# A change to a kernel

A Trainium2 kernel in raw Bass. Each change is traced through the code before it is run; then its result is given, and at the end why.

## The inputs

From the reference program:

~~~python
D_MODEL = 1024
BATCH = 1
SEQ = 512
DEPTH = 2
CHUNK = 64
N_MIXERS = 2
N_A = (DEPTH + 1) // 2
N_B = DEPTH // 2
D_RNN = D_MODEL
RG_BLOCKS = 4
RG_BW = D_RNN // RG_BLOCKS
CONV_W = 4
RG_C = 8.0
SB_HEADS = 16
SB_HEAD_DIM = D_MODEL // SB_HEADS
Q_BLOCK = 128
D_FF = int(math.ceil(8 * D_MODEL / 3 / 256) * 256)
RMS_EPS = 1e-6
GRID_W = 64
HEAD_DIM = 64
BLOCK = 128
A_HEADS = 8
A_KV = 2
B_HEADS = 8
B_KV = 2
WINDOW = 128
C_HEADS = 16
NA_ROWS = 8
NA_COLS = 16
MEM_LEN = 256
M_HEADS = 4
M_HEAD_DIM = 128
MEM_W = M_HEADS * M_HEAD_DIM
REL_BUCKETS = 32
REL_MAX_DIST = 128
ROPE_THETA = 10000.0
EPS = 1e-6
MIX_EVEN = A_HEADS * HEAD_DIM + B_HEADS * HEAD_DIM + MEM_W
MIX_ODD = C_HEADS * HEAD_DIM + MEM_W
SPLIT_EVEN = [A_HEADS * HEAD_DIM, A_KV * HEAD_DIM, A_KV * HEAD_DIM,
              B_HEADS * HEAD_DIM, B_KV * HEAD_DIM, B_KV * HEAD_DIM,
              MEM_W, MIX_EVEN]
IN_EVEN = sum(SPLIT_EVEN)
IN_ODD = sum(SPLIT_ODD)
N_EVEN = (DEPTH + 1) // 2
def setup_inputs(seed=0):
    out = dict(first_inputs(seed))
    for name, value in second_inputs(seed + 1).items():
        if name != "x":
            out[name + "_2"] = value
    return out
def setup_inputs(seed=0):
    import zlib
    import numpy as np
    out = dict(_drawn_inputs(seed))
    spreads = {}
    factors = {'norm_mix_g': 3.058,
     'norm_ffn_g': 2.798,
     'a_b_r': 8.0,
     'a_b_i': 8.0,
     'final_g': 2.829,
     'norm_gain_2': 5.211,
     'mem_norm_gain_2': 8.0,
     'q_norm_a_2': 8.0,
     'k_norm_a_2': 8.0,
     'sink_b_2': 8.0,
     'rel_bias_2': 3.503}
    for name, (base, spread) in spreads.items():
        noise = np.random.default_rng([zlib.crc32(name.encode()), seed]).standard_normal(out[name].shape)
        drawn = base * np.exp(spread * noise) if base else spread * noise
        out[name] = __import__('jax').numpy.asarray(drawn.astype(out[name].dtype))
    for name, factor in factors.items():
        out[name] = (out[name] * factor).astype(out[name].dtype)
    return out
~~~

## The kernel

This version passes the check below. Parts that the changes do not touch are left out, as marked.

~~~python
import math
from contextlib import ExitStack
import numpy as np
import concourse.bass as bass
from concourse import mybir
ACT = mybir.ActivationFunctionType
ALU = mybir.AluOpType
AX = mybir.AxisListType
F32 = mybir.dt.float32
F32R = mybir.dt.float32r
P = 128
S = 512
D = 1024
KD = D // P
# ... lines 15 to 17 left out
DH = 64
MEM = 256
# ... lines 20 to 25 left out
BW = 384
# ... lines 27 to 47 left out
def wait(eng, sem, value):
    if not isinstance(value, int) or value > 0:
        eng.wait_ge(sem, value)
STICK, GQA, WIN, MEMA, NBR = "stick", "gqa", "win", "mem", "nbr"
SEGS = [("stick", STICK, 8), ("gqa", GQA, 4), ("win", WIN, 4), ("mem0", MEMA, 2), ("nbr", NBR, 8), ("mem1", MEMA, 2)]
STEP0, OUT0, IN0, NRM0 = {}, {}, {}, {}
_g = _o = _i = _r = 0
for _s, _kind, _n in SEGS:
    STEP0[_s], OUT0[_s], IN0[_s], NRM0[_s] = _g, _o, _i, _r
# ... lines 57 to 61 left out
Y0 = {"rg": 0, "ffn0": 8, "sb": 30, "ffn1": 38, "even": 60, "odd": 72}
X0 = {n: 8 * i for i, n in enumerate(("rg_out", "down0a", "down0b", "sb_out", "down1a", "down1b", "even_out", "odd_out"))}
NORMS = {n: i for i, n in enumerate(("mem", "mix0", "ffn0", "mix1", "ffn1", "final", "even", "odd", "final2"))}
SQUARES = {n: 8 * (i if i < NORMS["even"] else i - 1) for n, i in NORMS.items()}
ROOTS = {n: max(0, MEM // P + (S // P) * (i - 1)) for n, i in NORMS.items()}
SPLITS = {n: 8 * i for i, n in enumerate(("mem", "mix0", "ffn0", "mix1", "ffn1", "even", "odd"))}
# ... lines 68 to 74 left out
def key_chunks(kind, b):
    if kind == STICK:
        return list(range(b + 1))
    if kind == GQA:
        return list(range(4))
# ... lines 80 to 85 stand in the diff
def program(nc, a):
    with ExitStack() as ctx:
        def sb(name, shape, dt=F32):
            return ctx.enter_context(nc.sbuf_tensor(name, shape, dt))
        def sem(name):
# ... lines 91 to 104 left out
        sq = sb("sq", [P, 2, S])
# ... lines 106 to 113 left out
        ht = sb("ht", [P, 2, S])
# ... lines 115 to 118 left out
        stat = sb("stat", [P, 5, 8])
        scr = sb("scr", [P, 12864])
        blk_mean, swap, below = consts[:, 0, :], consts[:, 1, :], consts[:, 2, :]
        def part(off, n, w):
            return scr[:, off:off + n * w].rearrange("p (n w) -> p n w", n=n)
        memX, memV, memO = part(0, KD, MEM), part(2048, 2, MEM), part(2560, 4, MEM)
        memHh = Yh[:, 8:12, :].rearrange("p a b -> p (a b)").rearrange("p (m s) -> p m s", s=MEM)
        memHl = Yl[:, 8:12, :].rearrange("p a b -> p (a b)").rearrange("p (m s) -> p m s", s=MEM)
        xp, xc, gr, gi = part(0, 2, 516), part(1032, 2, S), part(2056, 2, S), part(3080, 2, S)
        ga, gt, ge, hs, yr = part(4104, 2, S), part(5128, 2, S), part(6152, 2, S), part(7176, 2, S), part(8200, 2, S)
        wri = scr[:, 9224:10248].rearrange("p (g k n) -> p g k n", g=2, k=2)
        a2, lt = part(10248, 2, S), part(11272, 8, 8)
        QT, KT, VT, Vn = part(0, 2, S), part(1024, 2, S), part(2048, 2, S), part(3072, 2, S)
        Pb = part(4096, 4, S)
        PT = part(6144, 2, 4 * S)
        KT2 = part(10240, 2, S)
        ropes = part(11264, 2, S)
        rope_c, rope_s = ropes[:, 0, :], ropes[:, 1, :]
        beta, keep = part(10240, 2, S), part(11264, 2, S)
# ... lines 138 to 144 stand in the diff
        yt, xr = acc, gx
        ps = [ctx.enter_context(nc.psum_tensor(f"ps{i}", [P, S], F32)) for i in range(8)]
        d_memk, d_memv = dram("d_memk", (2, P, 4, MEM)), dram("d_memv", (2, P, 2, S))
        d_rel = dram("d_rel", (8, S))
        w_in = [sem("w_in0"), sem("w_in1")]
# ... lines 150 to 154 left out
        sq_ok, acc_ok = sem("sq_ok"), sem("acc_ok")
# ... lines 156 to 168 left out
        t_s, t_nm, t_e, t_p, t_t, t_pt = (sem(n) for n in ("t_s", "t_nm", "t_e", "t_p", "t_t", "t_pt"))
        t_in, t_nr = sem("t_in"), sem("t_nr")
        t_av = sem("t_av")
        v_tp, v_ok = sem("v_tp"), sem("v_ok")
        sb_ok, yt_ok = sem("sb_ok"), sem("yt_ok")
# ... lines 174 to 178 left out
        em_ok = sem("em_ok")
# ... lines 180 to 182 left out
        def v_col(name, i=0):
            return vec[:, VEC[name] + i:VEC[name] + i + 1]
        @block.sync
        def _(sp):
            def load(u, slot, src):
                wait(sp, w_lo, u - 1)
# ... lines 189 to 207 left out
        def _(pool):
# ... lines 209 to 226 left out
            pool.wait_ge(t_p, STEP0["gqa"])
            pool.wait_ge(t_av, STEP0["gqa"] // 4)
# ... lines 229 to 235 left out
            for i in range(4):
                if i >= 2:
                    pool.wait_ge(sb_ok, 8 * (i - 1))
                for h in range(2):
                    row = bass.AP(d_rel.tensor, (2 * i + h) * S, [[1, P], [1, BW]])
                    pool.dma_start(Ew[:, 2 * (i % 2) + h, :], row).then_inc(ew_in[i % 2], 16)
            def load_mem(layer, seg, n_v):
                pool.wait_ge(t_s, STEP0[seg])
# ... lines 244 to 246 left out
                pool.dma_start(memKa, d_memk[layer]).then_inc(m_in, 16)
                pool.dma_start(memVa, d_memv[layer]).then_inc(m_in, 16)
            load_mem(0, "win", 8 + 8 + 2)
            def load_bias(head, hp):
                for r in range(8):
# ... lines 252 to 279 stand in the diff
            def products(slot, bank, k, kc, rh, rl, n, first_k=0):
                hi, lo = Wh[:, slot, k * P:(k + 1) * P], Wl[:, slot, k * P:(k + 1) * P]
                pe.matmul(bank[:, 0:n], hi, rh[:, k, :], start=(k == 0), stop=False)
                pe.matmul(bank[:, 0:n], hi, rl[:, k, :], start=False, stop=False)
                return pe.matmul(bank[:, 0:n], lo, rh[:, k, :], start=False, stop=(k == kc - 1))
            def unit(u, slot, bank, kc=KD, rh=Hh, rl=Hl, n=S, ready=None, after=None):
                pe.wait_ge(w_lo, u + 1)
                for k in range(kc):
                    if ready:
                        pe.wait_ge(ready[0], ready[1] + k + 1)
                    mm = products(slot, bank, k, kc, rh, rl, n)
                    if k == kc - 1:
                        mm.then_inc(w_used, 1)
# ... lines 293 to 297 left out
            def mean_square(name, n=S, later=False):
                pe.wait_ge(acc_ok, SQUARES[name] + 8)
                if NORMS[name] == 0:
                    pe.wait_ge(c_in, 6 * 16)
                for c in range(n // P):
                    mm = pe.matmul(ps[6][:, c:c + 1], acc[:, c * P:(c + 1) * P], ones[:, 0:1], start=True, stop=True)
                mm.then_inc(ms_ok, 1)
                if not later:
                    spread(name, n)
            def spread(name, n=S, diag=rstd, bank=ps[6]):
                for c in range(n // P):
                    pe.wait_ge(rs_ok, ROOTS[name] + c + 1)
                    mm = pe.matmul(bank[:, c * P:(c + 1) * P], ones[:, :], diag[:, c * P:(c + 1) * P],
                                   start=True, stop=True)
                mm.then_inc(bc_ok, 1)
            def out_proj(name, kc, ybase):
                u0, x0 = UNIT0[name], X0[name]
                wait(pe, x_ok, x0)
                for m in range(2):
                    unit(u0 + m, m, ps[4 + m], kc, Yh, Yl, ready=(y_ok, ybase) if m == 0 else None)
                with pe.Fori(1, 4) as it:
                    for m in range(2):
                        pe.wait_ge(x_ok, 2 * it + (x0 + m - 1))
                        unit(2 * it + (u0 + m), m, ps[4 + m], kc, Yh, Yl)
            def ffn_in(name, chunks, p0, ready):
                u0 = UNIT0[name]
                def chunk(c, par):
                    wait(pe, s_prod, c + (p0 - 1))
# ... lines 326 to 329 left out
                else:
                    wait(pe, s_prod, p0 - 1)
                    first_units(u0, (ps[0], ps[2]), ready)
                chunk(1, 1)
                with pe.Fori(1, chunks // 2) as it:
                    for par in range(2):
                        chunk(2 * it + par, par)
            def transpose_v(vt, n):
                for c in range(n):
# ... lines 339 to 367 stand in the diff
            def values(g, par, h, o):
                pe.wait_ge(t_pt, g + 1)
                wait(pe, yt_ok, o)
                m = 2 * par + h
                for c in range(2):
                    mm = pe.matmul(ps[6][:, :], memVa[:, c, m * P:(m + 1) * P], PT[:, h, c * S:(c + 1) * S],
                                   start=(c == 0), stop=(c == 1), skip_group_check=True)
                mm.then_inc(t_av, 1)
            def values_pair(kind, g, par, o, grp, v_need):
                pe.wait_ge(t_pt, g + 1)
                pe.wait_ge(v_ok, v_need)
                wait(pe, yt_ok, o)
                for c in range(4):
                    q0, q1 = query_range(kind, c)
                    for h in range(2):
                        vb, off = {STICK: (par, h), NBR: (par, h), GQA: (0, grp), WIN: (1, grp)}[kind]
                        mm = pe.matmul(ps[6][64 * h:64 * h + 64, q0:q1],
                                       Vn[:, vb, c * P + 64 * off:c * P + 64 * off + 64], PT[:, h, c * S + q0:c * S + q1],
                                       start=(c == 0), stop=(c == 3), skip_group_check=True)
                        if c == 3:
                            mm.then_inc(t_av, 1)
            def pump(j, nu, u0, t0, slot0):
                for x in range(j * nu, (j + 1) * nu):
# ... lines 391 to 394 left out
                    mm = products((slot0 + q) % 2, ps[(slot0 + q) % 2], k, KD, Hh, Hl, S)
                    if k == 7:
                        mm.then_inc(w_used, 1)
# ... lines 398 to 405 left out
            for i in range(2, 16):
                wait(pe, taken, i - 3)
                unit(i, i % 2, ps[i % 4], KD, memHh, memHl, MEM)
                if i % 8 > 4 or i == 8:
                    nv = i - 5 if i <= 8 else i - 9
                    pe.wait_ge(taken, i)
                    wait(pe, v_ok, nv)
# ... lines 413 to 421 left out
            for n in range(RB):
                for q in range(4):
                    if q < 2:
                        wait(pe, xe_ok, 2 * n + q - 1)
                    else:
                        wait(pe, gs_ok, 2 * n + q - 3)
# ... lines 428 to 432 left out
                wait(pe, ri_ok, 4 * n)
                if n == 0:
                    pe.wait_ge(v_ok, 8)
                for t in range(4):
                    for k in range(2):
                        mm = pe.matmul(ps[4 + t][:, :], wri[:, t // 2, k, (t % 2) * P:(t % 2 + 1) * P], xc[:, k, :],
                                       start=(k == 0), stop=(k == 1))
                    mm.then_inc(ri_mm, 1)
# ... lines 441 to 449 left out
            def pairs8(seg, kind, name, nu, nv0):
                g0, o0, ub, tb = STEP0[seg], OUT0[seg], UNIT0[name], TAKEN0[name]
# ... lines 452 to 454 left out
                def pair(i, par, first, last):
                    n_pump = (0 if kind == STICK else 1) if last else nu
                    for j in range(8):
# ... lines 458 to 461 left out
                        if j == 1:
                            pe.wait_ge(taken, nu * i + (tb + 3))
                            wait(pe, v_ok, i + nv0)
# ... lines 465 to 472 left out
                with pe.Fori(0, 3) as it:
                    pair(2 * it + 1, 1, False, False)
                    pair(2 * it + 2, 0, False, False)
                pair(7, 1, False, True)
                g = g0 + 64
# ... lines 478 to 480 left out
            def mem_heads(seg, name, first_q):
                plain_units(name, first_q, 4)
                pe.wait_ge(taken, TAKEN0[name] + first_q + 4)
                pe.wait_ge(m_in, 32 * (1 if seg == "mem0" else 2))
                g0 = STEP0[seg]
# ... lines 486 to 492 stand in the diff
                            turn(MEMA, g - 2, (j - 2) % 8)
                        if j in (2, 6) and g - 3 >= g0:
                            hd = 2 * i + (j - 6) // 4
                            values(g - 3, hd // 2, hd % 2, OUT0[seg] + hd)
                turn(MEMA, g0 + 14, 6)
                turn(MEMA, g0 + 15, 7)
                values(g0 + 15, 1, 1, OUT0[seg] + 3)
            pairs8("stick", STICK, "sb_qkv", 3, 8)
            out_proj("sb_out", KD, Y0["sb"])
            ffn(1)
            def two_mean_squares():
                mean_square("final", later=True)
                pe.wait_ge(acc2_ok, KD)
                for c in range(4):
                    mm = pe.matmul(ps[7][:, c:c + 1], sg[:, c * P:(c + 1) * P], ones[:, 0:1], start=True, stop=True)
                mm.then_inc(ms_ok, 1)
            ub, tb = UNIT0["even_in"], TAKEN0["even_in"]
            def head_mean(n):
                pe.wait_ge(qs_ok, n)
                for c in range(4):
                    mm = pe.matmul(ps[7][:, 2 * c:2 * c + 2], sq[:, 0, c * P:(c + 1) * P], blk_mean[:, 0:P:DH],
                                   start=True, stop=True)
                mm.then_inc(qa_ms, 1)
            def head_spread(r):
                pe.wait_ge(qa_rs, r + 1)
                for c in range(4):
                    mm = pe.matmul(ps[7][:, c * P:(c + 1) * P], rstd[:, c * P:(c + 1) * P], ident[:, :],
                                   start=True, stop=True)
                mm.then_inc(qa_bc, 1)
            def swap_halves(r):
                pe.wait_ge(qa_qn, r + 1)
                pe.matmul(ps[7][:, :], swap, ht[:, 0, :], start=True, stop=True).then_inc(qa_sw, 1)
# ... lines 525 to 582 left out
        def _(act):
            def split(u, slot, kc):
# ... lines 585 to 587 left out
                wait(act, w_used, u - 1)
                act.activation(Wh[:, slot, 0:kc * P], Wr[:, slot, 0:kc * P], ACT.Copy).then_inc(w_hi, 1)
            def square(norm, m, src, n=S):
                wait(act, acc_ok, SQUARES[norm] + m - 1)
                act.activation(sq[:, m % 2, 0:n], src, ACT.Square).then_inc(sq_ok, 1)
# ... lines 593 to 596 left out
            def row_scale(norm, dst=rt, bank=ps[6], n=S):
                act.wait_ge(bc_ok, NORMS[norm] + 1)
                act.activation(dst[:, 0:n], bank[:, 0:n], ACT.Copy).then_inc(r_ok, 1)
            def chunk_hi(dst, src, gain):
                act.activation(dst, src, ACT.Copy, scale=gain).then_inc(hh_ok, 1)
            def out_proj(name, norm):
                u0, x0 = UNIT0[name], X0[name]
                for m in range(KD):
# ... lines 605 to 607 left out
                    if norm:
# ... lines 609 to 615 left out
                        if norm == "final":
                            wait(act, acc2_ok, m - 1)
                            act.activation(ht[:, m % 2, :], X[:, m, :], ACT.Square, scale=v_col("final", m)).then_inc(sg2_ok, 1)
            def ffn_in(name, chunks, p0, ybase, begun=False):
                u0 = UNIT0[name]
                def body(c, par, kc0, kc1):
                    split(2 * c + u0, 0, kc0)
                    act.wait_ge(s_gate, c + p0)
                    act.activation(sq[:, par, :], sq[:, par, :], ACT.Silu).then_inc(s_silu, 1)
                    split(2 * c + (u0 + 1), 1, kc1)
                    act.wait_ge(s_prod, c + p0)
                    act.activation(Yh[:, c - 1, :], ht[:, par, :], ACT.Copy).then_inc(yh_ok, 1)
                body(1, 0, 0 if begun else KD, KD)
                with act.Fori(1, chunks // 2) as it:
                    for par in range(2):
                        body(2 * it + par, 1 - par, KD, KD)
                body(chunks, 1, kc_of(u0 + 2 * chunks), kc_of(u0 + 2 * chunks + 1))
            def ffn(layer, norm):
                p0, y0 = 22 * layer, Y0[f"ffn{layer}"]
                root(f"ffn{layer}")
                split(UNIT0[f"gu{layer}a"] + 2, 0, KD)
                row_scale(f"ffn{layer}")
                ffn_in(f"gu{layer}a", FFA, p0, y0, True)
                out_proj(f"down{layer}a", None)
# ... lines 640 to 646 stand in the diff
                    wait(act, t_p, g - 1)
                    act.activation(beta[:, j % 2, 0:width], bank[:, 0:width], ACT.Sigmoid, scale=DH ** -0.5)
                    act.activation(keep[:, j % 2, 0:width], bank[:, 0:width], ACT.Sigmoid, scale=-DH ** -0.5)\
                        .then_inc(t_e, 1)
# ... lines 651 to 657 stand in the diff
                else:
                    wait(act, t_t, g - 3)
                    act.activation(Pb[:, x, 0:width], bank[:, 0:width], ACT.Exp, bias=stat[:, 1, j:j + 1],
# ... lines 661 to 670 stand in the diff
                act.activation(Yh[:, chunk, :], yt[:, :], ACT.Copy).then_inc(yh_ok, 1)
            def copy_v(nv, par):
                act.wait_ge(v_tp, nv)
                act.activation(Vn[:, par, :], ps[7][:, :], ACT.Copy).then_inc(v_ok, 1)
            split(0, 0, KD)
# ... lines 676 to 678 left out
            for m in range(KD):
                chunk_hi(memHh[:, m, :], memX[:, m, :], v_col("memg", m))
                square("mem", m, memX[:, m, :], MEM)
            root("mem", MEM)
            split(2, 0, KD)
            row_scale("mem", rm, n=MEM)
            def store_v(i):
                act.wait_ge(v_tp, (i - 3) if i < 8 else (i - 7))
                wait(act, m_st[i % 4], 16 * (i // 4))
                act.activation(memO[:, i % 4, :], ps[7][:, 0:MEM], ACT.Copy).then_inc(v_ok, 1)
# ... lines 689 to 705 left out
            act.activation(lt[:, 1, :], lt[:, 0, :], ACT.Exp, scale=-1.0).then_inc(lam_e, 1)
# ... lines 707 to 713 left out
            def rg_decay(n):
                act.wait_ge(ri_ok, 4 * n + 4)
                act.wait_ge(lam_ok, 2)
                for q in range(2):
                    act.activation(ga[:, q, :], gr[:, q, :], ACT.Exp, scale=lt[:, 6, 2 * n + q:2 * n + q + 1]).then_inc(a_ok, 1)
# ... lines 719 to 723 left out
            for n in range(RB):
# ... lines 725 to 734 left out
                for t in range(4):
                    act.wait_ge(ri_mm, 4 * n + t + 1)
                    act.activation((gr, gi)[t // 2][:, t % 2, :], ps[4 + t][:, :], ACT.Sigmoid,
                                   bias=v_col(("b_r", "b_i")[t // 2], 2 * n + t % 2)).then_inc(ri_ok, 1)
# ... lines 739 to 742 left out
            def take(tag, t, o=0):
                if tag == "gate":
                    act.wait_ge(taken, t)
                    wait(act, yt_ok, o)
                    act.activation(sg[:, :], gx[:, :], ACT.Tanh).then_inc(th_ok, 1)
                elif tag in ("ka", "qa"):
                    act.wait_ge(taken, t)
                    act.activation(sq[:, 0, :], sq[:, 1, :], ACT.Square).then_inc(qs_ok, 1)
            def pairs8(seg, kind, name, nu, nv0, tags, y0):
                g0, o0, ub, tb = STEP0[seg], OUT0[seg], UNIT0[name], TAKEN0[name]
                norm = "mix1" if kind == STICK else "odd"
# ... lines 754 to 756 left out
                split(ub + 3, 1, KD)
                def pair(i, par, first, last):
                    n_pump = (0 if kind == STICK else 1) if last else nu
                    for j in range(8):
                        g = 8 * i + (g0 + j)
# ... lines 762 to 769 stand in the diff
                        if j == 3 and not first:
                            y_hi(i + (o0 - 1), i - 1)
                        if last and kind == STICK and j == 0:
                            split(ub + 25, 1, KD)
                        for q in range(n_pump):
# ... lines 775 to 780 left out
                with act.Fori(0, 3) as it:
                    pair(2 * it + 1, 1, False, False)
                    pair(2 * it + 2, 0, False, False)
                pair(7, 1, False, True)
                g = g0 + 64
                copy_t(kind, g - 2, 6)
                copy_t(kind, g - 1, 7)
            def mem_heads(seg, name, first_q, y0):
                g0, o0 = STEP0[seg], OUT0[seg]
# ... lines 790 to 794 left out
                for i in range(2):
                    for j in range(8):
                        g = g0 + 8 * i + j
                        exps(MEMA, g, j)
                        if g - 2 >= g0:
                            jj = (j - 2) % 8
                            if jj % 4 == 0:
                                act.wait_ge(t_av, (g - 2) // 4 - 1)
# ... lines 803 to 824 left out
            def head_root(r):
                act.wait_ge(qa_ms, r + 1)
                act.activation(root_col[:, 0, :], ps[7][:, 0:8], ACT.Sqrt, bias=v_col("eps")).then_inc(qa_std, 1)
            ub, tb = UNIT0["even_in"], TAKEN0["even_in"]
            split(ub + 2, 0, KD)
            row_scale("final", bank=ps[7])
# ... lines 831 to 836 left out
            for i in range(8):
                kind = GQA if i < 4 else WIN
                first, nu = EVEN_PUMP[i]
                o = OUT0["gqa"] + i
                for j in range(8):
                    g = STEP0["gqa"] + 8 * i + j
# ... lines 843 to 850 stand in the diff
                    if i == 4 and j == 1:
                        copy_v(18, 1)
                    if i < 3 and j == 4:
                        head_root(i + 2)
                    if j == 3 and i > 0:
# ... lines 856 to 862 left out
            g = STEP0["mem0"]
            copy_t(WIN, g - 2, 6)
            copy_t(WIN, g - 1, 7)
# ... lines 866 to 868 left out
            out_proj("even_out", "odd")
# ... lines 870 to 876 left out
        def _(dve):
# ... lines 878 to 883 left out
            def add_square(norm, m, n=S):
                base = SQUARES[norm] + m
                dve.wait_ge(sq_ok, base + 1)
                if m == 0:
                    dve.tensor_copy(acc[:, 0:n], sq[:, 0, 0:n]).then_inc(acc_ok, 1)
                else:
                    dve.wait_ge(acc_ok, base)
                    dve.tensor_tensor(acc[:, 0:n], acc[:, 0:n], sq[:, m % 2, 0:n], ALU.add).then_inc(acc_ok, 1)
            def add_scaled(m):
                dve.wait_ge(sg2_ok, m + 1)
                if m == 0:
                    dve.tensor_copy(sg[:, :], ht[:, 0, :]).then_inc(acc2_ok, 1)
                else:
                    dve.wait_ge(acc2_ok, m)
                    dve.tensor_tensor(sg[:, :], sg[:, :], ht[:, m % 2, :], ALU.add).then_inc(acc2_ok, 1)
# ... lines 899 to 905 left out
            def chunk_lo(dst, src, gain, hi, count):
                dve.wait_ge(hh_ok, count)
                dve.scalar_tensor_tensor(dst, src, gain, hi.bitcast(F32), ALU.mult, ALU.subtract).then_inc(h_ok, 1)
# ... lines 909 to 922 left out
            def out_proj(name, nrm):
                u0, x0 = UNIT0[name], X0[name]
                for m in range(KD):
                    dve.wait_ge(w_used, u0 + m + 1)
                    if name in DOWNS:
                        wait(dve, x_ok, x0 + m)
# ... lines 929 to 936 left out
            def ffn_in(name, chunks, p0, y0, begun=False):
                u0 = UNIT0[name]
                def body(c, par, kc0, kc1):
                    dve.wait_ge(w_used, 2 * c + (u0 - 1))
                    dve.tensor_tensor(sq[:, par, :], ps[par][:, :], rt[:, :], ALU.mult).then_inc(s_gate, 1)
# ... lines 942 to 944 left out
                    wait(dve, y_ok, c + (y0 - 2))
                    dve.tensor_tensor(ht[:, par, :], sq[:, par, :], ps[2 + par][:, :], ALU.mult).then_inc(s_prod, 1)
                    split(2 * c + (u0 + 1), 1, kc1)
                    dve.wait_ge(yh_ok, c + y0)
                    dve.tensor_tensor(Yl[:, c - 1, :], ht[:, par, :], Yh[:, c - 1, :].bitcast(F32), ALU.subtract)\
                        .then_inc(y_ok, 1)
                body(1, 0, 0 if begun else KD, KD)
                with dve.Fori(1, chunks // 2) as it:
                    for par in range(2):
                        body(2 * it + par, 1 - par, KD, KD)
                body(chunks, 1, kc_of(u0 + 2 * chunks), kc_of(u0 + 2 * chunks + 1))
            def ffn(layer, nrm):
                p0, y0 = 22 * layer, Y0[f"ffn{layer}"]
                inverse_root(f"ffn{layer}")
                split(UNIT0[f"gu{layer}a"] + 2, 0, KD)
                dve.wait_ge(r_ok, SCALES[f"ffn{layer}"])
                ffn_in(f"gu{layer}a", FFA, p0, y0, True)
# ... lines 962 to 969 stand in the diff
                if kind == STICK:
                    dve.wait_ge(t_e, g + 1)
                    dve.tensor_tensor(beta[:, j % 2, w - P:w], beta[:, j % 2, w - P:w], below, ALU.mult).then_inc(t_in, 1)
                    wait(dve, t_p, g)
                    dve.tensor_tensor_scan(rest[:, S - w:S][:, ::-1], keep[:, j % 2, 0:w][:, ::-1],
                                           tri_free[:, S - w:S][:, ::-1], 1.0, ALU.mult, ALU.max).then_inc(t_in, 1)
                    wait(dve, t_t, g - 3)
                    dve.wait_ge(t_in, inner + 2)
                    dve.tensor_tensor(Pb[:, x, 0:w], beta[:, j % 2, 0:w], rest[:, S - w + 1:S + 1], ALU.mult).then_inc(t_p, 1)
                    return
                dve.wait_ge(t_s, g + 1)
                src = bank[:, 0:w]
                if kind in (WIN, NBR):
                    wait(dve, t_t, g - 3)
# ... lines 984 to 1001 stand in the diff
                dve.tensor_scalar(stat[:, 1, j:j + 1], stat[:, 0, j:j + 1], -scale, None, ALU.mult).then_inc(t_nm, 1)
# ... lines 1003 to 1009 stand in the diff
                if kind == WIN:
                    dve.tensor_tensor(stat[:, 2, j:j + 1], stat[:, 2, j:j + 1], stat[:, 4, j:j + 1], ALU.add).then_inc(t_nr, 1)
                    dve.wait_ge(t_nr, inner + 1)
                dve.reciprocal(stat[:, 3, j:j + 1], stat[:, 2, j:j + 1]).then_inc(t_nr, 1)
                dve.wait_ge(t_nr, inner + n_in)
                dve.tensor_scalar(Pb[:, j % 4, 0:w], Pb[:, j % 4, 0:w], stat[:, 3, j:j + 1], None, ALU.mult).then_inc(t_p, 1)
            def mixed(kind, heads_done, gate_t, y_done):
                dve.wait_ge(t_av, heads_done)
                wait(dve, y_ok, y_done)
# ... lines 1019 to 1022 left out
                if kind == NBR:
# ... lines 1024 to 1026 left out
                elif kind == WIN:
# ... lines 1028 to 1048 left out
            for i in range(16):
                dve.wait_ge(w_used, i + 1)
                if i % 8 < 4:
                    wait(dve, m_st[i % 4], 16 * (i // 4))
                    dve.tensor_tensor(memO[:, i % 4, :], ps[i % 4][:, 0:MEM], rm[:, :], ALU.mult).then_inc(taken, 1)
                else:
                    wait(dve, v_tp, i - 5 if i < 8 else i - 9)
                    dve.tensor_tensor(memV[:, i % 2, :], ps[i % 4][:, 0:MEM], rm[:, :], ALU.mult).then_inc(taken, 1)
# ... lines 1057 to 1089 left out
            def conv(n, q):
# ... lines 1091 to 1093 left out
                wait(dve, ri_mm, 4 * n)
# ... lines 1095 to 1108 left out
            def rg_scan(n):
# ... lines 1110 to 1113 left out
                wait(dve, yr_ok, 2 * n)
                wait(dve, y_ok, 2 * n)
# ... lines 1116 to 1120 left out
            for n in range(RB):
# ... lines 1122 to 1126 left out
                for q in range(2):
                    dve.wait_ge(w_used, u0 + 4 * n + q + 3)
                    wait(dve, yr_ok, 2 * n)
# ... lines 1130 to 1140 left out
            def take(tag, u, slot, par=0, prior=0):
                dve.wait_ge(w_used, u + 1)
                bank = ps[slot][:, :]
                if tag == "gate":
                    wait(dve, sg_ok, prior)
                    dve.scalar_tensor_tensor(gx[:, :], bank, 0.5, rt[:, :], ALU.mult, ALU.mult).then_inc(taken, 1)
                elif tag in ("q", "k", "v"):
                    dst = {"q": QT, "k": KT, "v": VT}[tag][:, par, :]
                    dve.tensor_tensor(dst, bank, rt[:, :], ALU.mult).then_inc(taken, 1)
# ... lines 1150 to 1162 left out
                elif tag == "kb":
                    for grp in range(2):
                        rows = slice(64 * grp, 64 * grp + 64)
                        for h in range(2):
                            ins = dve.tensor_tensor(KT2[64 * h:64 * h + 64, grp, :], ps[slot][rows, :], rt[rows, :], ALU.mult)
                    ins.then_inc(taken, 1)
                elif tag in ("ka", "qa"):
                    wait(dve, qa_qn, prior)
                    dve.tensor_tensor(sq[:, 1, :], bank, rt[:, :], ALU.mult).then_inc(taken, 1)
            def pairs8(seg, kind, name, nu, y0, tags):
                g0, o0, ub, tb = STEP0[seg], OUT0[seg], UNIT0[name], TAKEN0[name]
                norm = "mix1" if kind == STICK else "odd"
# ... lines 1175 to 1177 left out
                take(tags[0], ub, 0)
                take(tags[1], ub + 1, 1)
                split(ub + 3, 1, KD)
                take(tags[2], ub + 2, 0)
                def pair(i, par, first, last):
# ... lines 1183 to 1191 stand in the diff
                            mixed(kind, 2 * i + g0 // 4, None if kind == STICK else nu * i + (tb + 3), i + (y0 - 1))
                        if j == 4 and not first:
                            y_lo(i - 1, i + y0)
                        if last and kind == STICK and j == 0:
                            split(ub + 25, 1, KD)
# ... lines 1197 to 1203 left out
                with dve.Fori(0, 3) as it:
                    pair(2 * it + 1, 1, False, False)
                    pair(2 * it + 2, 0, False, False)
                pair(7, 1, False, True)
                after_exp(seg, kind, g0 + 63, 7)
            def mem_heads(seg, name, first_q, y0):
                g0, o0, ub = STEP0[seg], OUT0[seg], UNIT0[name]
                for q in range(4):
                    u = ub + first_q + q
                    dve.wait_ge(w_used, u + 1)
                    dve.tensor_tensor((QT, KT2)[q // 2][:, q % 2, :], ps[u % 2][:, :], rt[:, :], ALU.mult).then_inc(taken, 1)
# ... lines 1215 to 1270 left out
            def normalize(r, gain):
                dve.wait_ge(qa_bc, r + 1)
                dve.scalar_tensor_tensor(ht[:, 0, :], sq[:, 1, :], v_col(gain), ps[7][:, :], ALU.mult, ALU.mult).then_inc(qa_qn, 1)
            def rotate(r, par):
# ... lines 1275 to 1277 left out
                dve.tensor_tensor(ht[:, 1, :], ht[:, 0, :], rope_c, ALU.mult).then_inc(qa_t, 1)
# ... lines 1279 to 1281 left out
                if r:
                    dve.tensor_tensor(QT[:, par, :], ht[:, 1, :], rstd[:, :], ALU.add).then_inc(q_ok, 1)
# ... lines 1284 to 1308 left out
            for i in range(8):
                kind = GQA if i < 4 else WIN
                seg = kind
# ... lines 1312 to 1352 left out
def tables():
# ... lines 1354 to 1377 left out
    for g, lo, hi in ((0, 16, 48), (1, 0, 48), (3, 0, 32)):
        cq = 16 * g + 15 - (np.arange(P) % 16)[:, None]
        ck = 16 * g + np.arange(lo, hi)[None, :] - 16
        cs = np.clip(cq - 8, 0, 48)
# ... lines 1382 to 1384 left out
def kernel(**inputs):
# ... lines 1386 to 1403 left out
    odd = [0, 8, 16]
# ... lines 1405 to 1445 left out
~~~

## The check

Each version is built for the chip and then run in the instruction-level simulator with its race detector on. The run must end, and the outputs must be finite and agree with the reference within bounds. A version can fail by a data race, a semaphore race, a deadlock, NaN or inf, wrong values, a read of memory that it has not written, or a refusal by the build. The simulator fills memory that was never written with NaN and refuses most reads of bytes that still belong to an earlier tile. The race detector takes semaphore waits and drains, with what follows from them, as order. Queue order serves between TensorE's matmuls and transposes, except in the row-tile case below; on another engine it does not order a compute instruction's write after an earlier compute instruction's read, whatever the distance. It also counts as data races, when nothing orders them, two engines on one PSUM bank and 32-partition quadrant, reads included; two matmuls from different row tiles of one tiling mode into one bank and quadrant; and two Pool instructions in which different Q7 cores both read or both write the same 16 partitions, the cores being counted from each operand's start partition. A wait on an engine's compute instruction covers its earlier compute instructions. Most reads of SBUF or PSUM bytes last written under another tensor's name are refused, padding included.

## Change 1, to the kernel above

~~~diff
--- before.py
+++ after.py
@@ -80,6 +80,8 @@
     if kind == MEMA:
         return [0, 1]
     return [c for c in (b - 1, b, b + 1) if 0 <= c < 4]
+def head_block(kind, j):
+    return (j // 4, j % 4) if kind == MEMA else (j % 2, j // 2)
 def query_range(kind, c):
     blocks = [b for b in range(4) if c in key_chunks(kind, b)]
     return blocks[0] * P, (blocks[-1] + 1) * P
@@ -138,7 +140,9 @@
         rest = scr[:, 12288:12288 + S + 1]
         Ew = part(11264, 4, BW)
         En = part(10240, 2, BW)
-        Em = part(10240 + 2 * BW, 2, 8 * 112)
+        Em0 = part(10240 + 2 * BW, 2, 8 * 112)
+        Em = [[Em0[:, 0, :], Em0[:, 1, :]], [sq.rearrange("p a b -> p (a b)")[:, 0:8 * 112],
+                                             ht.rearrange("p a b -> p (a b)")[:, 0:8 * 112]]]
         memKa, memVa = part(1024, 4, MEM), part(2048, 2, S)
         onehot, rel = PT[0:32, 0, 0:S], PT[0:32, 0, S:S + 8]
         band, relv = PT[0:8, 0, 2 * S:3 * S], PT[0:8, 0, 3 * S:4 * S]
@@ -252,28 +256,33 @@
                     rows = bass.AP(a["rpb"].tensor, head * (15 * RPW) + r * RPW, [[1, 16], [RPW, 8], [1, 48]])
                     pool.dma_start(En[16 * r:16 * r + 16, hp, :].rearrange("p (k c) -> p k c", k=8), rows)\
                         .then_inc(en_in[hp], 16)
-            def mask_bias(i, hp):
+            def mask_bias(i, hp, par):
                 pool.wait_ge(en_in[hp], 128 * i + 128)
-                pool.wait_ge(sb_ok, 8 * i + (28 + 4 * hp))
+                pool.wait_ge(sb_ok, 8 * i + (23 + hp))
                 e3 = En[:, hp, :].rearrange("p (k c) -> p k c", k=8)
                 for lo, hi, off in ((16, 48, 0), (0, 48, 32), (0, 32, 80)):
                     w = hi - lo
                     n = w // 16
-                    pool.tensor_tensor(Em[:, hp, 8 * off:8 * (off + w)].rearrange("p (n k c) -> p n k c", n=n, k=8),
+                    pool.tensor_tensor(Em[par][hp][:, 8 * off:8 * (off + w)].rearrange("p (n k c) -> p n k c", n=n, k=8),
                                        e3[:, :, lo:hi].rearrange("p k (n c) -> p n k c", n=n),
                                        nmask[:, off:off + w].rearrange("p (n c) -> p n c", n=n).unsqueeze(2)
                                        .to_broadcast([P, n, 8, 16]), ALU.add).then_inc(em_ok, 1)
+            def next_bias(i, par):
+                for hp in range(2):
+                    pool.wait_ge(em_ok, 6 * i + (3 * hp - 3))
+                    load_bias(2 * i + hp, hp)
+                    mask_bias(i, hp, par)
             pool.wait_ge(sb_ok, 32)
             pool.wait_ge(t_s, STEP0["nbr"])
             for hp in range(2):
                 load_bias(hp, hp)
             for hp in range(2):
-                mask_bias(0, hp)
-            with pool.Fori(1, 8) as i:
-                for hp in range(2):
-                    pool.wait_ge(em_ok, 6 * i + (3 * hp - 3))
-                    load_bias(2 * i + hp, hp)
-                    mask_bias(i, hp)
+                mask_bias(0, hp, 0)
+            pool.wait_ge(acc_ok, SQUARES["odd"] + KD)
+            with pool.Fori(0, 3) as it:
+                next_bias(2 * it + 1, 1)
+                next_bias(2 * it + 2, 0)
+            next_bias(7, 1)
             load_mem(1, "mem1", 8 + 8 + 2 + 8)
         @block.tensor
         def _(pe):
@@ -339,29 +348,33 @@
                     mm = pe.transpose(ps[7][:, c * P:(c + 1) * P], vt[:, c * P:(c + 1) * P], ident[:, :])
                 mm.then_inc(v_tp, 1)
             def scores(kind, g, par, j, grp=0):
-                h, b = j // 4, j % 4
-                lo, hi = 64 * h, 64 * h + 64
-                bank = ps[2 + j % 2]
+                if j % 2:
+                    return
+                b = j // 2
                 if kind == WIN and g >= STEP0["win"] + 2:
-                    pe.wait_ge(sb_ok, g - STEP0["win"] - 1)
+                    pe.wait_ge(sb_ok, g - STEP0["win"])
                 else:
-                    wait(pe, t_e, g - 1)
+                    wait(pe, t_e, g)
                 cs = key_chunks(kind, b)
                 k0, k1 = cs[0] * P, (cs[-1] + 1) * P
-                if kind in (STICK, NBR):
-                    lhs, rhs, out = QT[lo:hi, par, :], KT[lo:hi, par, k0:k1], bank[:, 0:k1 - k0]
-                elif kind == GQA:
-                    lhs, rhs, out = QT[lo:hi, par, :], KT[lo:hi, grp, :], bank[:, :]
-                elif kind == WIN:
-                    lhs, rhs, out = QT[lo:hi, par, :], KT2[lo:hi, grp, k0:k1], bank[:, 0:k1 - k0]
-                else:
-                    m = 2 * par + h
-                    lhs, rhs, out = (QT, KT2)[par][:, h, :], memKa[:, m, :], bank[:, 0:MEM]
-                pe.matmul(out, lhs[:, b * P:(b + 1) * P], rhs, start=True, stop=True).then_inc(t_s, 1)
+                cuts = (k0, k0 + 256, k1) if k1 - k0 == S else (k0, k1)
+                for c0, c1 in zip(cuts, cuts[1:]):
+                    for h in range(2):
+                        lo, hi = 64 * h, 64 * h + 64
+                        keys = {GQA: KT[lo:hi, grp, c0:c1], WIN: KT2[lo:hi, grp, c0:c1]}.get(kind, KT[lo:hi, par, c0:c1])
+                        mm = pe.matmul(ps[2 + h][:, c0 - k0:c1 - k0], QT[lo:hi, par, b * P:(b + 1) * P], keys,
+                                       start=True, stop=True)
+                        if c1 == k1:
+                            mm.then_inc(t_s, 1)
+            def mem_scores(g, par, j):
+                h, b = head_block(MEMA, j)
+                wait(pe, t_e, g - 1)
+                pe.matmul(ps[2 + j % 2][:, 0:MEM], (QT, KT2)[par][:, h, b * P:(b + 1) * P], memKa[:, 2 * par + h, :],
+                          start=True, stop=True).then_inc(t_s, 1)
             def turn(kind, g, j):
                 pe.wait_ge(t_p, g + 1)
                 wait(pe, t_pt, g - 1)
-                cs = key_chunks(kind, j % 4)
+                cs = key_chunks(kind, head_block(kind, j)[1])
                 for n in range(len(cs)):
                     mm = pe.transpose(ps[4 + j % 2][:, n * P:(n + 1) * P], Pb[:, j % 4, n * P:(n + 1) * P], ident[:, :])
                 mm.then_inc(t_t, 1)
@@ -486,7 +499,7 @@
                 for i in range(2):
                     for j in range(8):
                         g = g0 + 8 * i + j
-                        scores(MEMA, g, i, j)
+                        mem_scores(g, i, j)
                         q = first_q + 4 + 2 * i
                         pump(j, 2, UNIT0[name] + q, TAKEN0[name] + q, q % 2)
                         if g - 2 >= g0:
@@ -640,7 +653,8 @@
                 ffn_in(f"gu{layer}b", FFB, p0 + FFA, y0 + FFA)
                 out_proj(f"down{layer}b", norm)
             def exps(kind, g, j, i=0):
-                width = P * len(key_chunks(kind, j % 4))
+                h, b = head_block(kind, j)
+                width = P * len(key_chunks(kind, b))
                 bank, x = ps[2 + j % 2], j % 4
                 if kind == STICK:
                     act.wait_ge(t_s, g + 1)
@@ -651,7 +665,7 @@
                     return
                 act.wait_ge(t_nm, g + (1 - STEP0["gqa"]))
                 if kind == WIN:
-                    act.activation(stat[:, 4, j:j + 1], v_col("sink", 2 * i + j // 4), ACT.Exp, bias=stat[:, 1, j:j + 1])
+                    act.activation(stat[:, 4, j:j + 1], v_col("sink", 2 * i + h), ACT.Exp, bias=stat[:, 1, j:j + 1])
                 if kind in (WIN, NBR):
                     act.activation(Pb[:, x, 0:width], Pb[:, x, 0:width], ACT.Exp, bias=stat[:, 1, j:j + 1],
                                    accum_out=stat[:, 2, j:j + 1]).then_inc(t_e, 1)
@@ -661,10 +675,11 @@
                                    scale=DH ** -0.5 if kind == GQA else P ** -0.5,
                                    accum_out=stat[:, 2, j:j + 1]).then_inc(t_e, 1)
             def copy_t(kind, g, j):
-                cs = key_chunks(kind, j % 4)
-                b, n = j % 4, len(cs)
+                h, b = head_block(kind, j)
+                cs = key_chunks(kind, b)
+                n = len(cs)
                 act.wait_ge(t_t, g + 1)
-                act.activation(PT[:, j // 4, :].rearrange("p (c q) -> p c q", c=4)[:, cs[0]:cs[0] + n, b * P:(b + 1) * P],
+                act.activation(PT[:, h, :].rearrange("p (c q) -> p c q", c=4)[:, cs[0]:cs[0] + n, b * P:(b + 1) * P],
                                ps[4 + j % 2][:, 0:n * P].rearrange("p (c q) -> p c q", c=n), ACT.Copy).then_inc(t_pt, 1)
             def y_hi(o, chunk):
                 act.wait_ge(yt_ok, o + 1)
@@ -762,8 +777,8 @@
                         exps(kind, g, j)
                         if not (first and j < 2):
                             jj = (j - 2) % 8
-                            if jj % 4 == 0:
-                                wait(act, t_av, 2 * i + (g0 // 4 + jj // 4 - 1))
+                            if jj < 2:
+                                wait(act, t_av, 2 * i + (g0 // 4 + jj - 1))
                             copy_t(kind, g - 2, jj)
                         if j == 1:
                             copy_v(i + (nv0 + 1), par)
@@ -843,8 +858,8 @@
                     exps(kind, g, j, i - 4)
                     if i > 0 or j >= 2:
                         jj = (j - 2) % 8
-                        if jj % 4 == 0:
-                            act.wait_ge(t_av, (g - 2) // 4 - 1)
+                        if jj < 2:
+                            act.wait_ge(t_av, (g - 2) // 8 * 2 + jj - 1)
                         if i == 0 and j == 2:
                             act.wait_ge(rel_st, 16)
                         copy_t(kind if j >= 2 else (GQA if i <= 4 else WIN), g - 2, jj)
@@ -962,8 +977,9 @@
                 out_proj(f"down{layer}a", None)
                 ffn_in(f"gu{layer}b", FFB, p0 + FFA, y0 + FFA)
                 out_proj(f"down{layer}b", nrm)
-            def before_exp(seg, kind, g, j, i=0):
-                bank, x, b = ps[2 + j % 2], j % 4, j % 4
+            def before_exp(seg, kind, g, j, i=0, par=0):
+                h, b = head_block(kind, j)
+                bank, x = ps[2 + j % 2], j % 4
                 w = P * len(key_chunks(kind, b))
                 n_in = 2 if kind == STICK else 1
                 inner = IN0[seg] + (g - STEP0[seg]) * n_in
@@ -984,18 +1000,18 @@
                     if kind == WIN:
                         sb_n = g - STEP0["win"]
                         off = {0: P}.get(b, 0)
-                        bias = Ew[:, 2 * (i % 2) + j // 4, off:off + w]
+                        bias = Ew[:, 2 * (i % 2) + h, off:off + w]
                     else:
                         sb_n = g - STEP0["nbr"] + 32
                         off = (0, 32, 32, 80)[b]
-                        bias = Em[:, j // 4, 8 * off:8 * off + w]
+                        bias = Em[par][h][:, 8 * off:8 * off + w]
                     dve.scalar_tensor_tensor(Pb[:, x, 0:w], src, DH ** -0.5, bias, ALU.mult, ALU.add).then_inc(sb_ok, 1)
                     dve.wait_ge(sb_ok, sb_n + 1)
                     src = Pb[:, x, 0:w]
                 dve.tensor_reduce(stat[:, 0, j:j + 1], src, AX.X, ALU.max).then_inc(t_in, 1)
                 dve.wait_ge(t_in, inner + 1)
                 if kind == WIN:
-                    dve.tensor_scalar(stat[:, 1, j:j + 1], stat[:, 0, j:j + 1], v_col("sink", 2 * i + j // 4), -1.0,
+                    dve.tensor_scalar(stat[:, 1, j:j + 1], stat[:, 0, j:j + 1], v_col("sink", 2 * i + h), -1.0,
                                       ALU.max, ALU.mult).then_inc(t_nm, 1)
                     return
                 scale = {GQA: DH ** -0.5, MEMA: P ** -0.5}.get(kind, 1.0)
@@ -1003,7 +1019,7 @@
             def after_exp(seg, kind, g, j):
                 if kind == STICK:
                     return
-                w = P * len(key_chunks(kind, j % 4))
+                w = P * len(key_chunks(kind, head_block(kind, j)[1]))
                 n_in = 2 if kind == WIN else 1
                 inner = NRM0[seg] + (g - STEP0[seg]) * n_in
                 dve.wait_ge(t_e, g + 1)
@@ -1183,9 +1199,9 @@
                     n_pump = (0 if kind == STICK else 1) if last else nu
                     for j in range(8):
                         g = 8 * i + (g0 + j)
-                        if kind == NBR and j % 4 == 0:
-                            dve.wait_ge(em_ok, 6 * i + (3 + 3 * (j // 4)))
-                        before_exp(seg, kind, g, j)
+                        if kind == NBR and j < 2:
+                            dve.wait_ge(em_ok, 6 * i + (3 + 3 * j))
+                        before_exp(seg, kind, g, j, par=par)
                         if not (first and j == 0):
                             after_exp(seg, kind, g - 1, (j - 1) % 8)
                         if j == 3 and not first:
~~~

### Trace

1. Hunks in order.
- `head_block`: memory attention keeps (j//4, j%4); other kinds get head j%2, block j//2.
- `Em`: set 0 stays in `scr`; set 1 lies in `sq` and `ht`.
- Pool: `mask_bias` takes `par`, its `sb_ok` wait changes, `next_bias` is added, and an `acc_ok` wait precedes the loop.
- `scores`: even j issues both heads into ps[2] and ps[3], waiting one step further; `mem_scores` is split off, `turn` re-indexed.
- ACT: widths, sink column, PT slot and `t_av` waits follow the new order.
- DVE: bias slices, sink column, widths and `em_ok` waits do too.

2. Is every (head, block) used once and consistently? j=0..7 gives (0,0),(1,0),(0,1),(1,1),(0,2),(1,2),(0,3),(1,3). The banks written are `ps[2 + h]`; readers use `ps[2 + j % 2]`, and h=j%2, so they agree. `copy_t` writes `PT[:, h, :]` at block b, and `values_pair` reads `PT[:, h, ...]`. `exps`, `before_exp`, `after_exp` and `turn` all take b from `head_block`. Bank ps[4+j%2] and Pb slot j%4 stay per step. Consistent.

3. Can PE overwrite a score bank still being read? At even g the wait is `t_e >= g`, so exps through g-1 are done and both banks were read. For GQA the DVE reduce precedes `t_nm`, which precedes the exp. For STICK the `keep` activation increments and follows `beta` on ACT. For WIN from g0+2, `sb_ok >= g - STEP0["win"]` says the masked scores of g-1 left the bank. At g=g0 the wait is `t_e`, covering the last GQA exp. At NBR start `t_e >= 144` covers mem0. At mem1 start, `mem_scores` waits g-1, enough for a bank used every second step, including after a pair. Closed.

4. Row tiles: head 0 uses partitions 0–63 and head 1 uses 64–127. Do they meet in a bank? Head 0 writes only ps[2], head 1 only ps[3]. For 512 keys the order is h0 left, h1 left, h0 right, h1 right; each bank sees one row tile. The second `start=True` clears the bank's bits but not its data, as the Trainium skill's PSUM page says, and nothing accumulates. Both increment `t_s`: could head 1's come first? The skill's tensor engine page says concurrent matmuls start and end in program order, so value g+1 is head 0's. Closed.

5. Does the stronger `t_e` wait close a cycle? At j=4, PE waits for exp(3). ACT has `exps(2)`, `copy_t` jj=0 (waiting `t_av`), then `exps(3)`. So `values_pair` of the previous pair must be issued before `scores` at j=4. Its call lies in omitted lines. The printed constraint: `turn` at j=4 is for jj=2 and waits `t_pt` on jj=0's copy, which waits on those values, so values already had to precede that turn. The previous pair's last copy is at j=1, and the memory branch issues values at j=2 with g-3. DVE's `before_exp(3)` needs `t_t` only through g-4 and precedes `mixed`. `turn(g-2)` at step g needs `t_p >= g-1`, produced by `after_exp(g-2)`, which follows `before_exp(g-1)`, whose scores are already issued. No cycle in printed lines; the even section's PE loop is omitted.

6. PT reuse. In `pairs8`, 2i+g0//4 values precede pair i. At jj=0 the wait is that minus 1, so head 0 of the last pair is read; at jj=1 it is the full count, so head 1 is. Pair 0 of STICK waits -1 and 0, which `wait` skips. In the even section g-2=64 gives 16-1=15 and g-2=65 gives 16; the last pair g-2=120,121 gives 29 and 30. Later blocks follow on ACT's queue after those waits. Closed.

7. `Em` double buffer. Pair i uses set i%2: `mask_bias(0, hp, 0)`, then it=0 makes 1 and 2, it=1 makes 3 and 4, it=2 makes 5 and 6, then 7. NBR's `par` is 1 for 2*it+1, 0 for 2*it+2, 1 for pair 7. Set reuse needs pair i-2's reads of head hp, the last at j=6+hp, where `sb_ok` is 32+8(i-2)+7+hp = 8i+23+hp, exactly the wait. For i=0 the preceding `sb_ok >= 32` protects Ew, which Em0 overlaps (11008..12800 against 11264..12800).

8. En and `em_ok`. `load_bias` for i, hp waits 6i+3hp-3. For i=1, hp=0 that is 3: the three adds of (0,0). For i=7, hp=1 it is 42, all adds of (6,1). DVE waits 6i+3+3j at j=0,1: 3 and 6 for i=0, 45 and 48 for i=7. With hp=j these match, and later blocks of each head follow. DMA overwrites En only after its readers complete.

9. Are `sq` and `ht` free? Pool waits `acc_ok >= SQUARES["odd"] + KD` = 48+8 = 56. The 56th increment is the DVE add that reads the last odd-norm square, so ACT's writes and DVE's reads of `sq` are done. `ht`'s printed even-section users are `normalize`, `rotate` and `swap_halves`; they end before `even_out`, and the DVE increment covers its own. During NBR the tags use `gx`, `sg`, QT, KT and VT; the "ka"/"qa" branch writing `sq` belongs to the even part. The final norm's ACT writes to `sq` come after mem1, whose ACT steps wait on `t_nm`, later on DVE than the last Em read. `mixed`'s NBR body is omitted, so its use of `ht` cannot be read. Does the `acc_ok` wait deadlock? Those adds belong to even_out, before NBR, and need nothing from Pool past `mask_bias(0)`.

10. Extents and legality. 8*112=896 fits 1024 in each of `sq` and `ht`; the last bias slice is 640+256=896. All are fp32 in SBUF, start at partition 0 and are written by Pool under the tensors' own names before DVE's `em_ok` wait. Each Q7 core serves the same 16 partitions in every add. `sq.rearrange` is called on the tensor itself rather than on a slice; whether the handle offers it cannot be settled from the printed lines, though the model lists rearrange on a tensor. Sink columns `2 * i + h` and `Ew[:, 2 * (i % 2) + h]` match the row loads.

11. Ew reuse: Pool waits `sb_ok >= 8*(i-1)` before reloading a slot for pair i, meaning all of pair i-2's eight steps. Both heads finish only at j=6,7, and the wait covers the whole pair. Closed.

12. No printed line yields a fault. The riskiest new access is Pool's write of `Em[1]` into `sq` and `ht`, closed by the `acc_ok` wait at 56 and, on reuse, by `8 * i + (23 + hp)`. Remaining risk is the tighter `t_e` wait against omitted PE steps. The forecast is a pass.

Verdict before the run: it passes the check (chance of passing: 75 in 100).

### Result

The version passed the check. It also gave the right result on a Trainium2 chip.

## Why change 1 passed

A near version failed with a data race:

~~~text
RaceCondition: Single-core race (core 0)
WRITE(sq) without proper synchronization with prior op WRITE(sq) which is Pool instruction #77, but this WRITE is only synchronized with Pool instructions through #4.
Prior Instruction I-723 :  PL TensorTensor wait:S[sb_ok]>=R[Pool_tmp_720] out=[dt.float32@sq_set:[[1024, 128], [1, 256]]] in=[dt.float32@scr_set+10256:[[12864, 128], [16, 2], [48, 8], [1, 16]], dt.float32@nmask_set:[[112, 128], [16, 2], [0, 8], [1, 16]]] op=AluOpType.add  update:S[em_ok]++1
[cut]
~~~

From that version to this one:

~~~diff
--- before.py
+++ after.py
@@ -279,4 +279,5 @@
             for hp in range(2):
                 mask_bias(0, hp, 0)
+            pool.wait_ge(acc_ok, SQUARES["odd"] + KD)
             with pool.Fori(0, 3) as it:
                 next_bias(2 * it + 1, 1)
~~~

The easiest place to break is Pool's early build of bias set 1. `Em[1]` now lies in `sq` and `ht`, and ACT also fills `sq` through `square`. Before the loop, Pool's gates are `sb_ok` at 32, `t_s` at STEP0["nbr"] = 144, and the waits inside `mask_bias(0, hp, 0)`. For i=1 the reuse waits ask for `sb_ok` 31 and 32, which hold already, so they do not order Pool against the squares of "odd" that follow mem0.

`pool.wait_ge(acc_ok, SQUARES["odd"] + KD)` asks for 48 + 8 = 56. That is the DVE add of the eighth odd-norm square, so both ACT's writes and DVE's reads of `sq` are over. Later reuse is held by `8 * i + (23 + hp)`, the count after the last read of pair i-2.

The near version differs only in that wait. Its message names Pool's TensorTensor write of 256 elements per partition into `sq`, from `scr_set+10256` (the `lo` = 16 slice of `En`), against another write to `sq`. That other write is likely ACT's `Square` for "odd"; the message does not name it. The rule comes from the message: two writes to the same bytes on different engines need a semaphore path between them.

The trace in hindsight. The forecast was right. Step 9 decided it: it placed `Em[1]` in `sq` and `ht` and closed the clash by the `acc_ok` wait, with 56 recounted as 48 + 8. Step 7's `8i+23+hp` and step 8's 3, 42, 45 and 48 also recount correctly. No step's conclusion is false, but step 5 is inexact for STICK: there `after_exp` returns at once and `before_exp(g-2)` raises `t_p`, which is earlier still and leaves the conclusion standing. Step 5 rested on the omitted PE loops, and its turn argument alone does not place the values before `scores` at j=4. Step 9 rested on the omitted NBR body of `mixed`, and step 10 left `sq.rearrange` on the tensor itself open. The result settles all three: no deadlock, no clash on `ht`, and the build accepts the view.

To carry over. When a second buffer is placed in scratch that another phase still uses, check that the first write into it waits for that phase's last reader and writer; a reuse wait counted on the new buffer's own readers may already be met on the first trip.
